# A change to a kernel

A Trainium2 kernel in raw Bass. Each change is traced through the code before it is run; then its result is given, and at the end why.

## The inputs

From the reference program:

~~~python
D_MODEL = 1024
BATCH = 1
SEQ = 512
DEPTH = 1
N_META = 16
CONV_WIDTH = 3
D_CONV = D_MODEL
CONV_GROUPS = 16
SB_HEAD_DIM = 64
SB_HEADS = 16
D_ATTN = SB_HEADS * SB_HEAD_DIM
N_BRANCH = 2
D_IN = 3 * D_CONV + 3 * D_ATTN + N_BRANCH * D_MODEL
D_FF = 2816
Q_BLOCK = 128
RMS_EPS = 1e-6
CHUNK = 64
SSM_WIDTH = 1024
SSM_GROUP = 16
SSM_GROUPS = SSM_WIDTH // SSM_GROUP
SSM_STATE = 64
DT_MIN = 1e-3
DT_MAX = 1e-1
MLA_HEADS = 16
QK_NOPE = 64
QK_ROPE = 32
V_HEAD = 64
Q_LORA = 256
KV_LORA = 256
MLA_WIDTH = MLA_HEADS * V_HEAD
ROPE_BASE = 10000.0
EPS = 1e-6
IN_SPLITS = (SSM_WIDTH, SSM_WIDTH, Q_LORA, KV_LORA, QK_ROPE, MLA_WIDTH, D_MODEL, D_MODEL)
IN_WIDTH = sum(IN_SPLITS)
_drawn_inputs = setup_inputs
def setup_inputs(seed=0):
    out = dict(first_inputs(seed))
    for name, value in second_inputs(seed + 1).items():
        if name != "x":
            out[name + "_2"] = value
    return out
def setup_inputs(seed=0):
    import zlib
    import numpy as np
    out = dict(_drawn_inputs(seed))
    spreads = {}
    factors = {'b_gate': 8.0,
     'b_ada_2': 6.686,
     'g_pre_2': 8.0,
     'ssm_log_dt_2': 34.12,
     'ssm_a_re_2': 64.0,
     'ssm_a_im_2': 24.296,
     'ssm_b_re_2': 36.664,
     'ssm_b_im_2': 37.4,
     'ssm_c_re_2': 35.4,
     'ssm_c_im_2': 37.784,
     'b_glu_2': 62.835,
     'g_q_norm_2': 8.0,
     'g_kv_norm_2': 8.0,
     'g_post_2': 50.31}
    for name, (base, spread) in spreads.items():
        noise = np.random.default_rng([zlib.crc32(name.encode()), seed]).standard_normal(out[name].shape)
        drawn = base * np.exp(spread * noise) if base else spread * noise
        out[name] = __import__('jax').numpy.asarray(drawn.astype(out[name].dtype))
    for name, factor in factors.items():
        out[name] = (out[name] * factor).astype(out[name].dtype)
    return out
~~~

## The kernel

This version passes the check below. Parts that the changes do not touch are left out, as marked.

~~~python
from contextlib import ExitStack
import concourse.bass as bass
from concourse import mybir
import numpy as np
F32 = mybir.dt.float32
F32R = mybir.dt.float32r
I32 = mybir.dt.int32
ALU = mybir.AluOpType
ACT = mybir.ActivationFunctionType
AX = mybir.AxisListType
P = 128
D = 1024
DT = D // P
META = 16
SEQ = 512
L1 = META + SEQ
HALF = L1 // 2
# ... lines 18 to 22 left out
FT = FF // P
# ... lines 24 to 59 left out
SCORE = 1440
# ... lines 61 to 66 left out
GROUPS, GP, NS = 64, 16, 64
SUB = 8
NC = SEQ // SUB
PAIRS = GROUPS // 2
PT_ = PAIRS // DT
GT = GROUPS // DT
LATT = 256 // P
# ... lines 74 to 135 left out
def build(nc, weights, cond, params, tokens, bmat, cmat, positions, out):
    ctx = ExitStack()
    with ctx:
        def sem(name):
            return ctx.enter_context(nc.semaphore(name))
# ... lines 141 to 147 left out
        U = [40960 + UNIT * k for k in range(9)]
# ... lines 149 to 174 left out
        M1 = M0 + 4 * SCORE + 5120
# ... lines 176 to 180 left out
        SQ = sb("SQ", [P, 2, L1], M1 + 12704)
        KS = [KS0, sb("KS1", [P, KPAD], M1 + 12704, F32R)]
        M2 = M1 + 16928
        IDENT = sb("IDENT", [P, P], M2)
        ONES = sb("ONES", [P, P], M2 + 512)
        STAGE = sb("STAGE", [P, 2, P], M2 + 1024)
        NTRI = sb("NTRI", [P, P], M2 + 2048, F32R)
        NONE = sb("NONE", [P, P], M2 + 2560, F32R)
        CR = sb("CR", [P, 16], M2 + 3072)
        CHL = sb("CHL", [P, DT, 2], M2 + 3136, F32R)
        MST = sb("MST", [48, P], M2 + 1024)
        NP = params.shape[1]
        RSTD = sb("RSTD", [P, 8], M2 + 3200)
        PRM = sb("PRM", [P, NP], M2 + 3360)
        M3 = -(-(M2 + 3360 + NP * 4) // 32) * 32
        MB = sb("MB", [P, 24], M3)
        GG = sb("GG", [P, 16], M3 + 96)
        LATER = sb("LATER", [P, 432], M1 + 8480)
        GH = sb("GH", [P, 432], M1 + 8480 + 1728, F32R)
# ... lines 200 to 208 left out
        US = sb("US", [P, GROUPS, NC], V[2])
# ... lines 210 to 222 left out
        assert V[8] + 24576 + 4096 <= M2
        GST = sb("GST", [P, S2], M3 + 160)
        SA1 = sb("SA1", [P, L1], M1 + 4224)
# ... lines 226 to 231 left out
        def places(start, end):
            at = [start]
            def place(name, shape, dt=F32):
                size = 4 * int(np.prod(shape[1:]))
                t = sb(name, shape, at[0], dt)
                at[0] += -(-size // 32) * 32
                assert at[0] <= end, name
                return t
            return place, at
        place, at5 = places(V[5], V[6])
        UT = place("UT", [P, 2, SUB, NC])
        tk0 = place("TK0", [P, GT, P])
        BT = place("BT", [P, 2, PT_ * P])
        BPR = place("BPR", [P, PT_, GP, SUB])
        BPI = place("BPI", [P, PT_, GP, SUB])
        TK = [tk0, sb("TK1", [P, GT, P], V[5])]
        tables_at = U[3] + 2 * FT * SEQ * 4
        assert tables_at + 4 * PAIRS * (4 * 8 + SUB + 1) == M1
        place, _ = places(tables_at, M1)
        WAR_ = place("WAR_", [P, PAIRS, 8])
        WAI = place("WAI", [P, PAIRS, 8])
        WBR = place("WBR", [P, PAIRS, 8])
        WBI = place("WBI", [P, PAIRS, 8])
        PWI = place("PWI", [P, PAIRS, SUB + 1])
        place, _ = places(M3 + 160 + 2048, 212800)
        PWR = place("PWR", [P, PAIRS, SUB + 1])
        MAG, COS, SIN, FR, FI = (place(f"PAR{i}", [P, PAIRS]) for i in range(5))
        place, _ = places(U[4], U[5])
        DTT, LRDT, THETA, TURNS, SINH, ABR, ABI, DEN, PT1, PT2, NUM = (place(f"SM{i}", [P, PAIRS]) for i in range(11))
        TS = place("TS", [P, 2, 4 * PAIRS])
        BM = place("BM", [P, 2, PAIRS, GP])
        C1 = place("C1", [P, PAIRS, GP])
        C2 = place("C2", [P, PAIRS, GP])
        BQ = [place(f"BQ{x}", [P, PAIRS, GP]) for x in range(2)]
        place, _ = places(U[5], U[3] + FT * SEQ * 4)
        RVR = place("RVR", [P, PAIRS, SUB])
        RVI = place("RVI", [P, PAIRS, SUB])
        BQR = [place(f"BQR{k}", [P, PT_, GP, SUB]) for k in range(2)]
        BQI = [place(f"BQI{k}", [P, PT_, GP, SUB]) for k in range(2)]
        BQ_ALIVE = (U[4] - U[3]) // (SEQ * 4)
        assert BQ_ALIVE == 8
        place, _ = places(M1 + 8480, M1 + 8480 + 4 * L1)
        TURN = [place(f"TURN{i}", [P, PAIRS]) for i in range(4)]
# ... lines 275 to 280 stand in the diff
        K1 = place("K1", [P, PT_, SUB + 1, GP])
        K2 = place("K2", [P, PT_, SUB + 1, GP])
# ... lines 283 to 307 stand in the diff
        LKH = place("LKH", [P, LATT * S2], F32R)
        LKL = place("LKL", [P, LATT * S2], F32R)
        place, at9 = places(V[5], V[6])
# ... lines 311 to 315 left out
        place, at10 = places(V[8], M2)
# ... lines 317 to 328 left out
        RC = place("RC", [P, 8])
        R2 = sb("R2", [P, S2], M2 + 1024)
# ... lines 331 to 338 stand in the diff
        Z = nc.alloc_psum_tensor("Z", [P, 1536], F32)
        ZT = nc.alloc_psum_tensor("ZT", [P, 512], F32)
        PTB = [Z[:, 1024:1536], ZT[:]]
        YP = Z[:, 1024:1536]
# ... lines 343 to 369 left out
        sq_done = sem("sq_done")
# ... lines 371 to 373 left out
        r_spread = sem("r_spread")
        xf_ready = sem("xf_ready")
        xh_ready = sem("xh_ready")
        xl_ready = sem("xl_ready")
# ... lines 378 to 426 left out
        pool_step = sem("pool_step")
        cm_landed = sem("cm_landed")
        nci_ready = sem("nci_ready")
        cq_ready = sem("cq_ready")
# ... lines 431 to 436 stand in the diff
        bp_landed = [sem(f"bp_landed{k}") for k in range(2)]
        dd_ready = sem("dd_ready")
# ... lines 439 to 443 left out
        s_ready = sem("s_ready")
        y_done = sem("y_done")
        tk_zeroed = sem("tk_zeroed")
# ... lines 447 to 453 stand in the diff
        up_done = sem("up_done")
        q_top = sem("q_top")
# ... lines 456 to 496 left out
        def _(sp):
# ... lines 498 to 520 left out
            def mix(m):
                for k, row in enumerate((2, 3, 6, 7, 4, 5, 8, 9)):
# ... lines 523 to 549 left out
            stream(N_UP + 8, N_U)
            for m in range(3):
                load_one(N_U + m)
# ... lines 553 to 563 stand in the diff
            def load_us(half):
                for k in range(2):
                    sp.wait_ge(u_stored[k], val(16 * (2 * half + 2)))
                g = slice(half * GROUPS // 2, (half + 1) * GROUPS // 2)
                src = u_dram.rearrange("(g p) j c -> (p j) g c", p=GP)
                sp.dma_start(US[:, g], src[:, g]).then_inc(us_landed[half], 16)
            for m in range(3, DT):
                load_one(N_U + m)
# ... lines 572 to 589 stand in the diff
                load_one(N_SSM + k)
                if k == 0:
                    load_us(0)
                store_u(4 + k)
            def load_kernel(m):
# ... lines 595 to 599 left out
                src = GS[:].rearrange("p (g n) -> p g n", g=GT)
                for j in range(SUB):
                    sp.dma_start(TK[m % 2][j::SUB, :, j * GP:], src[:, :, 0:P - j * GP]).then_inc(tk_landed, 16)
            load_kernel(0)
            load_us(1)
            for m in range(DT):
# ... lines 606 to 610 left out
                if m >= 1 and m + 2 < DT:
                    sp.wait_ge(y_done, m)
# ... lines 613 to 618 stand in the diff
            def store_gate(m):
                m = as_lin(m)
# ... lines 621 to 662 left out
        def _(pe):
            def job(n, t, xh, xl, ready=None, before=0, start=0, half=HALF):
# ... lines 665 to 669 left out
                for k in range(8):
                    w = slice(k * P, (k + 1) * P)
                    if ready is not None:
                        pe.wait_ge(ready, before + k + 1)
                    for i, (ws, xs) in enumerate(((WH, xh), (WH, xl), (WL, xh))):
                        for h in range(2):
                            a = k * L1 + start + h * half
                            mm = pe.matmul(o[:, 512 * h:512 * h + half], ws[:, s, w], xs[:, a:a + half],
                                           start=(k == 0 and i == 0), stop=(k == 7 and i == 2))
                mm.then_inc(job_done, 1)
            def real(n, t):
# ... lines 681 to 683 left out
                for k in range(8):
                    w = slice(k * P, (k + 1) * P)
                    for i, (ws, xs) in enumerate(((WH, XH), (WH, XL), (WL, XH))):
                        mm = pe.matmul(J[t % 2][:, 0:SEQ], ws[:, n % SPLIT, w], xs[:, k * L1 + META:(k + 1) * L1],
                                       start=(k == 0 and i == 0), stop=(k == 7 and i == 2))
                mm.then_inc(job_done, 1)
            def ada(n, width, first, last, before):
# ... lines 691 to 697 left out
                for k in range(tiles):
                    for i, ws in enumerate((WH, WL)):
                        mm = pe.matmul(ZT[0:2, 0:width], CHL[:, k0 + k], ws[:, s, k * width:(k + 1) * width],
# ... lines 701 to 704 left out
            def turn_mod():
                pe.wait_ge(mod_landed, 16)
                pe.transpose(ZT[:, 0:48], MST[:], IDENT[0:48, 0:48]).then_inc(mod_turned, 1)
# ... lines 708 to 722 left out
            def spread(e, width):
# ... lines 724 to 726 left out
                for b in range(n):
                    if width > SEQ:
                        half, at = b // 3, b % 3 * w
                        dst, first = o[:, half, at:at + w], at == 0
                    else:
                        dst, first = o[:, b * w:(b + 1) * w], b == 0
                    mm = pe.matmul(dst, RSTD[0:w, b:b + 1].to_broadcast([w, P]), IDENT[0:w, 0:w],
                                   start=first, stop=True, skip_group_check=True)
                mm.then_inc(r_spread, 1)
# ... lines 736 to 777 left out
            def values(h, t):
# ... lines 779 to 786 left out
                for kt, a, b, c in parts:
                    half = a // HALF
                    at = 512 * half - HALF * half
# ... lines 790 to 830 left out
            job(N_MIX, T_MIX + 1, XH, XL, xl_ready)
# ... lines 832 to 855 left out
            def up(i):
                first = i.reg is None and i.base == 0
                job(N_UP + 2 * i, T_UP + 2 * i, XH, XL, xl_ready if first else None, DT, start=LIVE, half=HALFK)
                real(N_UP + 2 * i + 1, T_UP + 2 * i + 1)
            repeat(pe, FT, 2, up)
            for m in range(DT):
                t = T_DOWN + m
                pe.wait_ge(read_out[slot(t)], nth(t))
                for k in range(FT):
                    b = FT * m + k
                    n, w = N_DOWN + b // 8, slice(b % 8 * P, (b % 8 + 1) * P)
# ... lines 867 to 870 left out
                    for i, (ws, xs) in enumerate(((WH, FH), (WH, FL), (WL, FH))):
                        mm = pe.matmul(J[t % 2][:, 0:SEQ], ws[:, n % SPLIT, w], xs[:, k * SEQ:(k + 1) * SEQ],
# ... lines 873 to 887 left out
            def job2(n, t, xh, xl, ready=None, before=0):
# ... lines 889 to 892 left out
                for k in range(8):
                    w = slice(k * P, (k + 1) * P)
                    if ready is not None:
                        pe.wait_ge(ready, before + k + 1)
                    for i, (ws, xs) in enumerate(((WH, xh), (WH, xl), (WL, xh))):
                        mm = pe.matmul(o[:, 0:S2], ws[:, s, w], xs[:, k * S2:(k + 1) * S2],
# ... lines 899 to 903 left out
            for m in range(DT - 1):
                job2(N_U + m, t_u(m), X2H, X2L, xl_ready if m == 0 else None, 2 * DT)
            def half_rows(x):
                return slice(64 * x, 64 * x + 64)
            def states_in(m):
# ... lines 909 to 911 left out
                for x, b in enumerate((BPR[m % 2], BPI[m % 2])):
                    for pr in range(PT_):
                        mm = pe.transpose(J[t % 2][:, 512 * x + P * pr:512 * x + P * (pr + 1)],
# ... lines 915 to 932 stand in the diff
                pe.wait_ge(us_landed[m // 4], 16)
                for g in range(GT):
                    pr, r = g // 2, half_rows(g % 2)
                    for x in range(2):
                        at = 512 * (m % 2) + PT_ * NC * x + NC * pr
                        mm = pe.matmul(Z[r, at:at + NC], BT[:, x, P * pr + 64 * (g % 2):P * pr + 64 * (g % 2) + 64],
                                       US[:, GT * m + g], start=True, stop=True, skip_group_check=True)
                mm.then_inc(b_done, 1)
            def turn_y(m):
# ... lines 942 to 944 left out
                for i in range(SUB):
                    for x in range(2):
                        r = half_rows(x)
                        mm = pe.matmul(ZT[r, NC * i:NC * (i + 1)], YT[r, i].rearrange("p a q -> p (a q)"), IDENT[r, r],
                                       start=True, stop=True, skip_group_check=True)
# ... lines 950 to 952 left out
            for m in range(DT):
# ... lines 954 to 961 left out
                for a in range(PT_):
                    for g in (a, a + PT_):
# ... lines 964 to 979 stand in the diff
                if k == 0:
                    turn_y(DT - 1)
# ... lines 982 to 988 left out
            pe.wait_ge(xl_ready, 3 * DT + LATT)
            def attend(m):
                n, t, h = N_ATT + 4 * m, T_ATT + 8 * m, 2 * m
                s = n % SPLIT
                def gate(j, first, last):
# ... lines 994 to 998 left out
                    for k in range(first, last):
                        w = slice(k * P, (k + 1) * P)
                        for i, (ws, xs) in enumerate(((WH, X2H), (WH, X2L), (WL, X2H))):
                            mm = pe.matmul(o, ws[:, (n + 2 + j) % SPLIT, w], xs[:, k * S2:(k + 1) * S2],
# ... lines 1003 to 1005 left out
                def up(j, turn, xh, xl):
                    pe.wait_ge(read_out[slot(turn)], nth(turn))
                    for k in range(LATT):
                        w = slice((LATT * j + k) * P, (LATT * j + k + 1) * P)
                        for i, (ws, xs) in enumerate(((WH, xh), (WH, xl), (WL, xh))):
                            mm = pe.matmul(J[turn % 2][:, 0:S2], ws[:, s, w], xs[:, k * S2:(k + 1) * S2],
# ... lines 1012 to 1017 left out
                if m.reg is None and m.base == 0:
                    pe.wait_ge(xl_ready, 3 * DT + 2 * LATT)
# ... lines 1020 to 1022 left out
                def score(u):
# ... lines 1024 to 1026 left out
                    for a, (qs, ks) in enumerate(((Q2H, K2H), (Q2H, K2L), (Q2L, K2H))):
                        mm = pe.matmul(Z[:, 512 * (u % 2):512 * (u % 2) + P * (i + 1)], qs[x][:, P * i:P * (i + 1)],
                                       ks[x][:, 0:P * (i + 1)], start=a == 0, stop=a == 2, skip_group_check=True)
                    mm.then_inc(s_done, 1)
                def turn_weights(u):
# ... lines 1032 to 1035 left out
                    for j in range(i + 1):
                        mm = pe.transpose(PTB[u % 2][:, P * j:P * (j + 1)], PB[:, u % 2, P * j:P * (j + 1)], IDENT[:])
                    mm.then_inc(pt_done, 1)
                def values2(x):
# ... lines 1040 to 1042 left out
                    for j in range(4):
                        for a, (vs, ps) in enumerate(((V2H, PTH), (V2H, PTL), (V2L, PTH))):
                            mm = pe.matmul(J[(t + 6 + x) % 2][:, P * j:S2], vs[:, P * j:P * (j + 1)],
                                           ps[:, j, P * j:], start=(j == 0 and a == 0), stop=(j == 3 and a == 2),
                                           skip_group_check=True)
# ... lines 1048 to 1058 left out
                for k in range(4):
                    mm = pe.transpose(J[(t + 4) % 2][:, P * k:P * (k + 1)], R2[:, P * k:P * (k + 1)], IDENT[:])
                mm.then_inc(v2_turned, 1)
                def z_m(first, last):
                    for k in range(first, last):
                        w = slice(k * P, (k + 1) * P)
                        for i, (ws, xs) in enumerate(((WH, X2H), (WH, X2L), (WL, X2H))):
                            mm = pe.matmul(J[(t + 5) % 2][:, 0:S2], ws[:, (n + 1) % SPLIT, w],
# ... lines 1067 to 1104 left out
        def _(act):
# ... lines 1106 to 1240 left out
            def gates(m):
                n = N_GATE + 4 * m
                first = m.base == 0 and m.reg is None
                for j, g in enumerate((CT, CV)):
# ... lines 1245 to 1268 left out
            for m in range(DT):
# ... lines 1270 to 1275 left out
                if m == 0:
                    act.activation(DTT[:], PRM[:, a_ldt:a_ldt + PAIRS], ACT.Exp).then_inc(trig_out, 1)
# ... lines 1278 to 1308 left out
                act.activation(FH[:, cols(i * SEQ, SEQ)], CT[:, 0:SEQ], ACT.Copy).then_inc(f_hi, 1)
            repeat(act, BQ_ALIVE, 2, up)
# ... lines 1311 to 1317 stand in the diff
                t = T_DOWN + m
                while n < down_slots_after(m):
                    split_hi(n)
                    n += 1
                if m % 4 == 3:
                    act.wait_ge(job_done, val(N_DOWN + FT * (m + 1) // 8))
# ... lines 1324 to 1329 stand in the diff
                q = as_lin(q)
                act.wait_ge(sq_summed, val(q - 1))
# ... lines 1332 to 1343 left out
            def kernel_out(m):
# ... lines 1345 to 1353 left out
                act.activation(GS[:].rearrange("p (r x n) -> p x r n", x=2, n=P),
                               J[(t + 1) % 2][0:GP, :].rearrange("p (x r n) -> p x r n", x=2, n=P), ACT.Copy)\
# ... lines 1356 to 1370 left out
            for m in range(DT):
# ... lines 1372 to 1381 left out
                act.activation(YT[:].rearrange("p i a q -> p a i q"), YP.rearrange("p (a i q) -> p a i q", a=PT_, i=SUB),
# ... lines 1383 to 1394 left out
            for k in range(4):
# ... lines 1396 to 1405 left out
                dst = (LQH, LKH)[k // LATT]
                act.activation(dst[:, k % LATT * S2:(k % LATT + 1) * S2], [CT, VT][k % 2][:, 0:S2], ACT.Copy)\
# ... lines 1408 to 1514 left out
        def _(dve):
            def split_lo(n):
# ... lines 1517 to 1520 left out
                dve.tensor_tensor(WL[:, n % SPLIT, :], WR[:, n % RAW, :], WH[:, n % SPLIT, :].bitcast(F32),
                                  ALU.subtract).then_inc(w_lo, 1)
# ... lines 1523 to 1538 left out
            def rooted(e, width):
                dve.wait_ge(r_spread, val(e + 1))
# ... lines 1541 to 1543 left out
            def normed(src, g, e, r, count, start=0):
                def normed_lo(k):
                    s = slice(k * L1 + start, (k + 1) * L1)
                    dve.wait_ge(xh_ready, val(count * DT + k + 1))
                    low(XL[:, s], [CT, VT][k % 2][:, 0:L1 - start], XH[:, s]).then_inc(xl_ready, 1)
                for m in range(DT):
                    if m >= 2:
                        dve.wait_ge(xl_ready, val(count * DT + m - 1))
# ... lines 1552 to 1711 left out
            def link(ins):
                steps[0] += 1
                ins.then_inc(setup, 1)
                dve.wait_ge(setup, steps[0])
            def mul(o, x, y):
                link(dve.tensor_tensor(o, x, y, ALU.mult))
            def add(o, x, y, op=ALU.add):
                link(dve.tensor_tensor(o, x, y, op))
            def cmul(o_r, o_i, a_r, a_i, b_r, b_i, t1, t2):
                mul(t1, a_r, b_r)
                mul(t2, a_i, b_i)
                add(o_r, t1, t2, ALU.subtract)
                mul(t1, a_r, b_i)
                mul(t2, a_i, b_r)
                add(o_i, t1, t2)
# ... lines 1727 to 1733 left out
            def parameters(part):
# ... lines 1735 to 1740 left out
                if part == 2:
# ... lines 1742 to 1750 left out
                    link(dve.tensor_scalar(NUM[:], ABR[:], 1.0, None, ALU.subtract))
                if part == 3:
# ... lines 1753 to 1758 left out
                    add(FI[:], PT1[:], PT2[:], ALU.subtract)
# ... lines 1760 to 1764 left out
                if part in (4, 5):
                    for k in ((1, 2), (4,))[part - 4]:
                        w = [P, PAIRS, k]
                        t1_, t2_ = (TS[:, x, 0:PAIRS * k].rearrange("p (a b) -> p a b", b=k) for x in range(2))
                        cmul(PWR[:, :, k + 1:2 * k + 1], PWI[:, :, k + 1:2 * k + 1],
                             PWR[:, :, k:k + 1].to_broadcast(w), PWI[:, :, k:k + 1].to_broadcast(w),
# ... lines 1771 to 1785 left out
            def add_normed(f, stride, g, r, count, start):
                for m in range(DT):
                    s = slice(m * L1 + start, (m + 1) * L1)
# ... lines 1789 to 1841 left out
            def low2(m):
                dve.wait_ge(xh_ready, val(2 * DT + m + 1))
                s = slice(m * S2, (m + 1) * S2)
# ... lines 1845 to 1851 stand in the diff
                dve.scalar_tensor_tensor(out=[CT, VT][m % 2][:, 0:S2], in0=r, scalar=GG[:, m:m + 1],
                                         in1=H[:, m * L1 + META:(m + 1) * L1],
                                         op0=ALU.mult, op1=ALU.mult).then_inc(xf_ready, 1)
                if m:
                    low2(m - 1)
# ... lines 1857 to 1871 stand in the diff
                mul(V1[:], br, wc)
                mul(V2[:], bi, ws)
                add(VR[:], V1[:], V2[:])
                mul(V1[:], bi, wc)
                mul(V2[:], br, ws)
                add(VI[:], V1[:], V2[:], ALU.subtract)
                flat = [x[:].rearrange("p a c -> p (a c)") for x in (MT, VR, VI, V1, V2)]
                link(dve.tensor_tensor_scan(flat[3], flat[0], flat[1], 0.0, ALU.mult, ALU.add))
                link(dve.tensor_tensor_scan(flat[4], flat[0], flat[2], 0.0, ALU.mult, ALU.add))
                if positive(m - 1):
# ... lines 1882 to 1891 stand in the diff
                    split_lo(N_U + 3 + m)
                dve.wait_ge(ut_copied, val(m + 1))
# ... lines 1894 to 1901 stand in the diff
                                          PRM[r, a_d:a_d + GROUPS].unsqueeze(2).to_broadcast(w),
                                          ALU.mult).then_inc(dd_ready, 1)
# ... lines 1904 to 1921 left out
            def low_lat(k):
                dve.wait_ge(xh_ready, val(3 * DT + k + 1))
                s = slice(k % LATT * S2, (k % LATT + 1) * S2)
                low((LQL, LKL)[k // LATT][:, s], [CT, VT][k % 2][:, 0:S2], (LQH, LKH)[k // LATT][:, s]).then_inc(xl_ready, 1)
            def latent(first, r):
                for k in range(first, first + LATT):
                    if k >= 2:
                        dve.wait_ge(xl_ready, val(3 * DT + k - 1))
# ... lines 1930 to 2070 left out
            for m in range(DT):
                s = slice(m * S2, (m + 1) * S2)
# ... lines 2073 to 2076 left out
        def _(pool):
            pool.memset(STAGE[:], 1.0).then_inc(zeroed_pool, 1)
            pool.memset(IDENT[:], 1.0).then_inc(zeroed_pool, 1)
# ... lines 2080 to 2083 left out
            pool.affine_select(out=IDENT[:], in_=IDENT[:], compare_op=ALU.is_equal, fill=0.0,
# ... lines 2085 to 2108 left out
            def link(ins):
                steps[0] += 1
                ins.then_inc(pool_step, 1)
                pool.wait_ge(pool_step, steps[0])
            def tt(o, x, y, op=ALU.mult):
                return pool.tensor_tensor(o, x, y, op)
            gather_squares(Q_MIX, SA1, KEPT)
            pool.wait_ge(pow_ready, 1)
            def turned(o_r, o_i, a_r, a_i, b_r, b_i, t1, t2):
                link(tt(t1, a_r, b_r))
                link(tt(t2, a_i, b_i))
                link(tt(o_r, t1, t2, ALU.subtract))
                link(tt(t1, a_r, b_i))
                link(tt(t2, a_i, b_r))
                link(tt(o_i, t1, t2, ALU.add))
            pool.wait_ge(mat_landed, 16)
            wide = [P, PAIRS, GP]
            turned(BQ[0][:], BQ[1][:], FR[:].unsqueeze(2).to_broadcast(wide), FI[:].unsqueeze(2).to_broadcast(wide),
                   BM[:, 0], BM[:, 1], C1[:], C2[:])
            for j in range(SUB):
# ... lines 2129 to 2135 stand in the diff
                rr, ri = (x[:, ps].unsqueeze(2).to_broadcast(w) for x in (RVR, RVI))
                bbr, bbi = (x[:, ps].unsqueeze(3).to_broadcast(w) for x in BQ)
                k1, k2 = (x[:].rearrange("p a q -> p (a q)").rearrange("p (a q j) -> p a q j", a=PT_, q=GP)
# ... lines 2139 to 2141 left out
                link(tt(k1, bbr, rr))
                link(tt(k2, bbi, ri))
                link(tt(BQR[m % 2][:], k1, k2, ALU.subtract))
                pool.dma_start(bp_dram[m, 0], BQR[m % 2][:].rearrange("p a q j -> p (a q j)")).then_inc(bq_stored[m % 2], 16)
                link(tt(k1, bbr, ri))
                link(tt(k2, bbi, rr))
                tt(BQI[m % 2][:], k1, k2, ALU.add).then_inc(bq_ready, 1)
# ... lines 2149 to 2153 left out
            for _ in range(3):
                link(tt(m8, m8, m8))
# ... lines 2156 to 2161 left out
            for number, (wr, wi) in ((3, (WBR, WBI)), (6, (WAR_, WAI))):
                link(pool.memset(wr[:, :, 0:1], 1.0))
                link(pool.memset(wi[:, :, 0:1], 0.0))
                for k in (1, 2, 4):
                    w = [P, PAIRS, k]
                    t1_, t2_ = (TUW[:, x, 0:PAIRS * k].rearrange("p (a b) -> p a b", b=k) for x in range(2))
                    ur, ui = turns[1 + number % 2]
                    turned(wr[:, :, k:2 * k], wi[:, :, k:2 * k],
                           ur.unsqueeze(2).to_broadcast(w), ui.unsqueeze(2).to_broadcast(w),
                           wr[:, :, 0:k], wi[:, :, 0:k], t1_, t2_)
                    if number < 8:
# ... lines 2173 to 2178 stand in the diff
            pool.wait_ge(nci_ready, 1)
            def outputs(m):
                ps = slice(PT_ * m, PT_ * (m + 1))
                w = [P, PT_, SUB + 1, GP]
                pr, pi = (x[:, ps].unsqueeze(3).to_broadcast(w) for x in (PWR, PWI))
                cr, nci = CM[:, 0, ps].unsqueeze(2).to_broadcast(w), NCI[:, ps].unsqueeze(2).to_broadcast(w)
# ... lines 2185 to 2201 stand in the diff
                if m < DT - 1:
                    gather_one(Q_FFN, m, SA1, SEQ)
# ... lines 2204 to 2231 left out
def interleave(*ws):
    return np.concatenate([w[:, None] for w in ws], axis=1)
INV_FREQ = np.tile(np.power(np.float32(10000.0), -np.arange(0, ROPE, 2, dtype=np.float32) / np.float32(ROPE)), 8)
SIGN = np.concatenate([np.full(64, 0.5), np.tile(np.repeat([-1.0, 1.0], 16), 2)]).astype(np.float32)
def kernel(**inputs):
# ... lines 2237 to 2275 left out
    vectors = [
# ... lines 2277 to 2282 left out
        ("ssm_d", np.tile(a["ssm_d_2"].reshape(GROUPS, GP), (1, SUB))),
        ("inv_freq", INV_FREQ), ("sign", SIGN),
    ]
    params, at = [], 0
    for name, vec in vectors:
        params.append(tiles(vec))
        PARAM[name] = at
        at += params[-1].shape[1]
# ... lines 2291 to 2307 left out
~~~

## The check

Each version is built for the chip and then run in the instruction-level simulator with its race detector on. The run must end, and the outputs must be finite and agree with the reference within bounds. A version can fail by a data race, a semaphore race, a deadlock, NaN or inf, wrong values, a read of memory that it has not written, or a refusal by the build. The simulator fills memory that was never written with NaN and refuses most reads of bytes that still belong to an earlier tile. The race detector takes semaphore waits and drains, with what follows from them, as order. Queue order serves between TensorE's matmuls and transposes, except in the row-tile case below; on another engine it does not order a compute instruction's write after an earlier compute instruction's read, whatever the distance. It also counts as data races, when nothing orders them, two engines on one PSUM bank and 32-partition quadrant, reads included; two matmuls from different row tiles of one tiling mode into one bank and quadrant; and two Pool instructions in which different Q7 cores both read or both write the same 16 partitions, the cores being counted from each operand's start partition. A wait on an engine's compute instruction covers its earlier compute instructions. Most reads of SBUF or PSUM bytes last written under another tensor's name are refused, padding included.

## Change 1, to the kernel above

~~~diff
--- before.py
+++ after.py
@@ -275,6 +275,11 @@
         TU1 = place("TU1", [P, PAIRS])
         TU2 = place("TU2", [P, PAIRS])
         TUW = place("TUW", [P, 2, 4 * PAIRS])
+        place, _ = places(M1 + 12704, M2)
+        WQC = place("WQC", [P, PT_, 8, 8])
+        WQS = place("WQS", [P, PT_, 8, 8])
+        WK1 = place("WK1", [P, PT_, 8, 8])
+        WK2 = place("WK2", [P, PT_, 8, 8])
         place, _ = places(U[1], U[2])
         CM = place("CM", [P, 2, PAIRS, GP])
         NCI = place("NCI", [P, PAIRS, GP])
@@ -283,25 +288,22 @@
         CQR = place("CQR", [P, PT_, SUB + 1, GP])
         CQI = place("CQI", [P, PT_, SUB + 1, GP])
         place, at6 = places(V[6], tables_at)
-        BBR = place("BBR", [P, PAIRS, GP])
-        BBI = place("BBI", [P, PAIRS, GP])
+        BBS = place("BBS", [P, GROUPS, GP])
         YT = place("YT", [P, SUB, PT_, GP])
         DD = place("DD", [P, GROUPS, GP])
-        CPR = [place(f"CPR{k}", [P, PT_, SUB + 1, GP]) for k in range(3)]
-        CPI = [place(f"CPI{k}", [P, PT_, SUB + 1, GP]) for k in range(3)]
+        CPS = [place(f"CPS{k}", [P, GT, SUB + 1, GP]) for k in range(3)]
         GS = place("GS", [GP, GT * P])
         BPR = [BPR, place("BPR1", [P, PT_, GP, SUB])]
         BPI = [BPI, place("BPI1", [P, PT_, GP, SUB])]
         place, at7 = places(M1, M2)
-        WC = place("WC", [P, PT_, 8, 8])
-        WS = place("WS", [P, PT_, 8, 8])
+        WC = [place(f"WC{k}", [P, PT_, 8, 8]) for k in range(2)]
+        WS = [place(f"WS{k}", [P, PT_, 8, 8]) for k in range(2)]
         VR = place("VR", [P, PT_, NC])
         VI = place("VI", [P, PT_, NC])
         V1 = place("V1", [P, PT_, NC])
         V2 = place("V2", [P, PT_, NC])
         MT = place("MT", [P, PT_, NC])
-        SR = [place(f"SR{k}", [P, PT_, NC + 1]) for k in range(2)]
-        SI = [place(f"SI{k}", [P, PT_, NC + 1]) for k in range(2)]
+        SS = [place(f"SS{k}", [P, GT, NC + 1]) for k in range(2)]
         place, at8 = places(V[2], V[3])
         LQH = place("LQH", [P, LATT * S2], F32R)
         LQL = place("LQL", [P, LATT * S2], F32R)
@@ -331,8 +333,9 @@
         mod_dram = nc.dram_tensor("mod_dram", (2, 24 * P), F32).ap()
         u_dram = nc.dram_tensor("u_dram", (D, SUB, NC), F32).ap()
         res_dram = nc.dram_tensor("res_dram", (P, DT, S2), F32).ap()
-        cp_dram = nc.dram_tensor("cp_dram", (DT, 2, P, PT_ * (SUB + 1) * GP), F32).ap()
-        bb_dram = nc.dram_tensor("bb_dram", (2, P, PAIRS * GP), F32).ap()
+        cp_dram = nc.dram_tensor("cp_dram", (DT, 2, P // 2, PT_, 2, (SUB + 1) * GP), F32).ap()
+        bb_dram = nc.dram_tensor("bb_dram", (2, P // 2, PAIRS, 2, GP), F32).ap()
+        wt_dram = nc.dram_tensor("wt_dram", (DT, 2, P, PT_ * NC), F32).ap()
         bp_dram = nc.dram_tensor("bp_dram", (DT, 2, P, PT_ * SUB * GP), F32).ap()
         gate_dram = nc.dram_tensor("gate_dram", (DT, P, S2), F32).ap()
         J = [nc.alloc_psum_tensor(f"J{s}", [P, 1024], F32) for s in range(2)]
@@ -431,6 +434,9 @@
         cq_stored = [sem(f"cq_stored{x}") for x in range(2)]
         cp_landed = [sem(f"cp_landed{k}") for k in range(3)]
         bq_ready = sem("bq_ready")
+        wq_ready = sem("wq_ready")
+        wq_stored = [sem(f"wq_stored{x}") for x in range(2)]
+        wt_landed = [sem(f"wt_landed{k}") for k in range(2)]
         bb_stored = sem("bb_stored")
         bb_landed = sem("bb_landed")
         bq_stored = [sem(f"bq_stored{k}") for k in range(2)]
@@ -447,7 +453,6 @@
         tables_ready = sem("tables_ready")
         ygelu = sem("ygelu")
         yt_turned = sem("yt_turned")
-        y_half = sem("y_half")
         yg_ready = sem("yg_ready")
         pos_landed = sem("pos_landed")
         pattern = sem("pattern")
@@ -553,11 +558,14 @@
             sp.wait_ge(h_ready, 2 * DT)
             sp.dma_start(res_dram, H[:].rearrange("p (m t) -> p m t", m=DT)[:, :, META:]).then_inc(res_saved, 16)
             def load_cp(m):
-                for x, dst in enumerate((CPR[m % 3], CPI[m % 3])):
-                    sp.dma_start(dst[:].rearrange("p a i q -> p (a i q)"), cp_dram[m, x]).then_inc(cp_landed[m % 3], 16)
+                sp.dma_start(CPS[m % 3][:].rearrange("p g i q -> p (g i q)"),
+                             cp_dram[m].rearrange("x n a e f -> (x n) (a e f)")).then_inc(cp_landed[m % 3], 16)
             def load_bp(m):
                 for x, dst in enumerate((BPR[m % 2], BPI[m % 2])):
                     sp.dma_start(dst[:].rearrange("p a q j -> p (a q j)"), bp_dram[m, x]).then_inc(bp_landed[m % 2], 16)
+            def load_turns(m):
+                for x, dst in enumerate((WC[m % 2], WS[m % 2])):
+                    sp.dma_start(dst[:].rearrange("p a b c -> p (a b c)"), wt_dram[m, x]).then_inc(wt_landed[m % 2], 16)
             def store_u(m):
                 sp.wait_ge(ut_copied, val(m + 1))
                 sp.dma_start(u_dram[m * P:(m + 1) * P], UT[:, m % 2]).then_inc(u_stored[m % 2], 16)
@@ -572,18 +580,23 @@
                 if m >= 4:
                     store_u(m - 4)
                 if m == 4:
-                    sp.wait_ge(bb_stored, 32)
-                    for x, dst in enumerate((BBR, BBI)):
-                        sp.dma_start(dst[:].rearrange("p a q -> p (a q)"), bb_dram[x]).then_inc(bb_landed, 16)
+                    sp.wait_ge(bb_stored, 64)
+                    sp.dma_start(BBS[:].rearrange("p g q -> p (g q)"),
+                                 bb_dram.rearrange("x n a e q -> (x n) (a e q)")).then_inc(bb_landed, 16)
                 if m in (5, 6):
                     sp.wait_ge(bq_stored[0], 16 * DT)
                     sp.wait_ge(bq_stored[1], 16 * DT)
-                    sp.wait_ge(cq_stored[0], 16 * DT)
-                    sp.wait_ge(cq_stored[1], 16 * DT)
+                    sp.wait_ge(cq_stored[0], 32 * DT)
+                    sp.wait_ge(cq_stored[1], 32 * DT)
                     load_bp(m - 5)
                     load_cp(m - 5)
                 if m == 7:
                     load_cp(2)
+                    sp.wait_ge(wq_stored[0], 16 * DT)
+                    sp.wait_ge(wq_stored[1], 16 * DT)
+                    sp.wait_ge(xl_ready, 3 * DT)
+                    load_turns(0)
+                    load_turns(1)
             sp.wait_ge(res_saved, 16)
             sp.wait_ge(xl_ready, 3 * DT)
             for k in range(4):
@@ -613,6 +626,9 @@
                     load_cp(m + 2)
                 if m + 1 < DT:
                     load_kernel(m + 1)
+                if m + 2 < DT:
+                    sp.wait_ge(s_ready, m + 1)
+                    load_turns(m + 2)
             for n in range(N_SSM + 4 + DT, N_ATT):
                 load_one(n)
             sp.dma_start(POSI[:], positions.partition_broadcast(P)).then_inc(pos_landed, 16)
@@ -915,18 +931,16 @@
                                           b[:, pr].rearrange("p q j -> p (q j)"), IDENT[:])
                 mm.then_inc(bt_turned, 1)
                 pe.wait_ge(read_out[slot(t + 1)], nth(t + 1))
-                pe.wait_ge(cp_landed[m % 3], 32 * (m // 3 + 1))
+                pe.wait_ge(cp_landed[m % 3], 16 * (m // 3 + 1))
                 if m == 0:
                     pe.wait_ge(dd_ready, 2)
-                    pe.wait_ge(bb_landed, 32)
+                    pe.wait_ge(bb_landed, 16)
                 for g in range(GT):
-                    pr, r = g // 2, half_rows(g % 2)
-                    for x, (bb, cp) in enumerate(((BBR, CPR[m % 3]), (BBI, CPI[m % 3]))):
-                        at = 512 * (g % 2) + P * (g // 2)
-                        mm = pe.matmul(J[(t + 1) % 2][0:GP, at:at + P], bb[r, PT_ * m + pr],
-                                       cp[r, pr, 0:SUB].rearrange("p i q -> p (i q)"),
-                                       start=x == 0, stop=False, skip_group_check=True)
-                    mm = pe.matmul(J[(t + 1) % 2][0:GP, at:at + GP], IDENT[r, r.start:r.start + GP], DD[r, GT * m + g],
+                    at = 512 * (g % 2) + P * (g // 2)
+                    pe.matmul(J[(t + 1) % 2][0:GP, at:at + P], BBS[:, GT * m + g],
+                              CPS[m % 3][:, g, 0:SUB].rearrange("p i q -> p (i q)"),
+                              start=True, stop=False, skip_group_check=True)
+                    mm = pe.matmul(J[(t + 1) % 2][0:GP, at:at + GP], IDENT[:, 0:GP], DD[:, GT * m + g],
                                    start=False, stop=True, skip_group_check=True)
                 mm.then_inc(g_done, 1)
                 pe.wait_ge(read_out[slot(t)], nth(t) + 1)
@@ -964,16 +978,11 @@
                         pe.matmul(YP[half_rows(g // PT_), P * a:P * (a + 1)], US[:, GT * m + g], TK[m % 2][:, g],
                                   start=a == 0, stop=False, skip_group_check=True)
                 pe.wait_ge(s_ready, val(m + 1))
-                for odd in range(2):
-                    for x, (cp, st) in enumerate(((CPR[m % 3], SR[m % 2]), (CPI[m % 3], SI[m % 2]))):
-                        for g in (odd, PT_ + 1 - odd, odd + 2, PT_ + 3 - odd):
-                            pr, r, at = g // 2, half_rows(g % 2), P * (g % PT_)
-                            mm = pe.matmul(YP[half_rows(g // PT_), at:at + P], st[r, pr, 0:NC],
-                                           cp[r, pr, 1:SUB + 1].rearrange("p i q -> p (i q)"),
-                                           start=False, stop=x == 1, skip_group_check=True)
-                    if odd == 0:
-                        mm.then_inc(y_half, 1)
-                        pe.wait_ge(y_half, m + 1)
+                for a in range(PT_):
+                    for g in (a, a + PT_):
+                        mm = pe.matmul(YP[half_rows(g // PT_), P * a:P * (a + 1)], SS[m % 2][:, g, 0:NC],
+                                       CPS[m % 3][:, g, 1:SUB + 1].rearrange("p i q -> p (i q)"),
+                                       start=False, stop=True, skip_group_check=True)
                 mm.then_inc(y_done, 1)
             for k in range(4):
                 job2(N_LAT + k, T_LAT + k, X2H, X2L)
@@ -1311,7 +1320,7 @@
             act.wait_ge(bq_ready, DT)
             for k in range(2):
                 act.wait_ge(bq_stored[k], 16 * DT)
-            act.wait_ge(bb_stored, 32)
+            act.wait_ge(bb_stored, 64)
             repeat(act, FT - BQ_ALIVE, 2, lambda i: up(i + BQ_ALIVE))
             n = N_DOWN + SPLIT - 1
             for m in range(DT):
@@ -1324,6 +1333,9 @@
                 else:
                     act.wait_ge(down_done, val(m + 1 - m // 4))
                 act.activation(F2[:, m * SEQ:(m + 1) * SEQ], J[t % 2][:, 0:SEQ], ACT.Copy)
+                if m == 0:
+                    for x in range(2):
+                        act.wait_ge(wq_stored[x], 16 * DT)
                 square(Q_FFN + m, halves(J[t % 2][:, 0:SEQ]), HALFS)
             root(3, SEQ)
             def square2(q, src):
@@ -1845,7 +1857,7 @@
                 dve.scalar_tensor_tensor(out=X2L[:, s], in0=[CT, VT][m % 2][:, 0:S2], scalar=MB[:, m:m + 1],
                                          in1=X2H[:, s].bitcast(F32), op0=ALU.add, op1=ALU.subtract).then_inc(xl_ready, 1)
             for x in range(2):
-                dve.wait_ge(cq_stored[x], 16 * DT)
+                dve.wait_ge(cq_stored[x], 32 * DT)
             for m in range(DT):
                 if m >= 2:
                     dve.wait_ge(xl_ready, val(2 * DT + m - 1))
@@ -1857,15 +1869,14 @@
             low2(DT - 1)
             split_lo(N_U + 3)
             split_lo(N_U + 4)
+            def half_rows(x):
+                return slice(64 * x, 64 * x + 64)
             def states(m):
                 ps = slice(PT_ * m, PT_ * (m + 1))
-                w4 = [P, PT_, 8, 8]
-                cmul(WC[:], WS[:], WAR_[:, ps].unsqueeze(3).to_broadcast(w4), WAI[:, ps].unsqueeze(3).to_broadcast(w4),
-                     WBR[:, ps].unsqueeze(2).to_broadcast(w4), WBI[:, ps].unsqueeze(2).to_broadcast(w4),
-                     VR[:].rearrange("p a (b c) -> p a b c", b=8), VI[:].rearrange("p a (b c) -> p a b c", b=8))
                 link(dve.tensor_copy(MT[:], MAG[:, ps].unsqueeze(2).to_broadcast([P, PT_, NC])))
                 link(dve.memset(MT[:, :, 0:1], 0.0))
-                wc, ws = (x[:].rearrange("p a b c -> p a (b c)") for x in (WC, WS))
+                wc, ws = (x[m % 2][:].rearrange("p a b c -> p a (b c)") for x in (WC, WS))
+                dve.wait_ge(wt_landed[m % 2], 32 * (m // 2 + 1))
                 dve.wait_ge(b_done, val(m + 1))
                 br, bi = (Z[:, 512 * (m % 2) + PT_ * NC * x:512 * (m % 2) + PT_ * NC * (x + 1)]
                           .rearrange("p (a c) -> p a c", a=PT_) for x in range(2))
@@ -1882,10 +1893,13 @@
                     dve.wait_ge(y_done, val(m - 1))
                 mul(VR[:], V1[:], wc)
                 mul(VI[:], V2[:], ws)
-                add(SR[m % 2][:, :, 1:], VR[:], VI[:], ALU.subtract)
+                for e in range(2):
+                    add(SS[m % 2][0:64, e::2, 1:], VR[half_rows(e)], VI[half_rows(e)], ALU.subtract)
                 mul(VR[:], V1[:], ws)
                 mul(VI[:], V2[:], wc)
-                dve.tensor_tensor(SI[m % 2][:, :, 1:], VR[:], VI[:], ALU.add).then_inc(s_ready, 1)
+                add(SS[m % 2][64:P, 0::2, 1:], VR[half_rows(0)], VI[half_rows(0)])
+                dve.tensor_tensor(SS[m % 2][64:P, 1::2, 1:], VR[half_rows(1)], VI[half_rows(1)], ALU.add)\
+                   .then_inc(s_ready, 1)
                 dve.wait_ge(s_ready, m + 1)
             for m in range(DT):
                 if m >= 2:
@@ -1894,8 +1908,7 @@
                 dve.nop().then_inc(read_out[t_u(m) % 2], 1)
                 if m == 1:
                     for k in range(2):
-                        link(dve.memset(SR[k][:, :, 0:1], 0.0))
-                        link(dve.memset(SI[k][:, :, 0:1], 0.0))
+                        link(dve.memset(SS[k][:, :, 0:1], 0.0))
                     for x in range(2):
                         r, w = slice(64 * x, 64 * x + 64), [64, GROUPS, GP]
                         dve.tensor_tensor(DD[r], IDENT[r, 64 * x:64 * x + GP].unsqueeze(1).to_broadcast(w),
@@ -2129,7 +2142,8 @@
                 pool.tensor_copy(RVR[:, :, j], PWR[:, :, SUB - 1 - j])
                 link(pool.tensor_copy(RVI[:, :, j], PWI[:, :, SUB - 1 - j]))
             for x in range(2):
-                pool.dma_start(bb_dram[x], BQ[x][:].rearrange("p a q -> p (a q)")).then_inc(bb_stored, 16)
+                for e in range(2):
+                    pool.dma_start(bb_dram[x, :, :, e], BQ[x][64 * e:64 * e + 64]).then_inc(bb_stored, 16)
             def inputs(m):
                 ps = slice(PT_ * m, PT_ * (m + 1))
                 w = [P, PT_, GP, SUB]
@@ -2173,6 +2187,28 @@
                         square_turn(number)
                     number += 1
             pool.nop().then_inc(tables_ready, 1)
+            def chunk_turns(m):
+                ps = slice(PT_ * m, PT_ * (m + 1))
+                w4 = [P, PT_, 8, 8]
+                ar, ai = (x[:, ps].unsqueeze(3).to_broadcast(w4) for x in (WAR_, WAI))
+                br, bi = (x[:, ps].unsqueeze(2).to_broadcast(w4) for x in (WBR, WBI))
+                link(tt(WK1[:], ar, br))
+                link(tt(WK2[:], ai, bi))
+                if m:
+                    pool.wait_ge(wq_stored[0], 16 * m)
+                tt(WQC[:], WK1[:], WK2[:], ALU.subtract).then_inc(wq_ready, 1)
+                pool.wait_ge(wq_ready, 2 * m + 1)
+                pool.dma_start(wt_dram[m, 0], WQC[:].rearrange("p a b c -> p (a b c)")).then_inc(wq_stored[0], 16)
+                link(tt(WK1[:], ar, bi))
+                link(tt(WK2[:], ai, br))
+                if m:
+                    pool.wait_ge(wq_stored[1], 16 * m)
+                tt(WQS[:], WK1[:], WK2[:], ALU.add).then_inc(wq_ready, 1)
+                pool.wait_ge(wq_ready, 2 * m + 2)
+                pool.dma_start(wt_dram[m, 1], WQS[:].rearrange("p a b c -> p (a b c)")).then_inc(wq_stored[1], 16)
+            pool.wait_ge(r_spread, 3)
+            for m in range(DT):
+                chunk_turns(m)
             pool.wait_ge(job_done, N_DOWN)
             pool.dma_start(CM[:], cmat).then_inc(cm_landed, 16)
             pool.wait_ge(cm_landed, 16)
@@ -2185,17 +2221,21 @@
                 link(tt(K1[:], cr, pr))
                 link(tt(K2[:], nci, pi))
                 if m:
-                    pool.wait_ge(cq_stored[0], 16 * m)
+                    pool.wait_ge(cq_stored[0], 32 * m)
                 tt(CQR[:], K1[:], K2[:], ALU.add).then_inc(cq_ready, 1)
                 pool.wait_ge(cq_ready, 2 * m + 1)
-                pool.dma_start(cp_dram[m, 0], CQR[:].rearrange("p a i q -> p (a i q)")).then_inc(cq_stored[0], 16)
+                for e in range(2):
+                    pool.dma_start(cp_dram[m, 0, :, :, e], CQR[64 * e:64 * e + 64].rearrange("p a i q -> p a (i q)"))\
+                        .then_inc(cq_stored[0], 16)
                 link(tt(K1[:], nci, pr))
                 link(tt(K2[:], cr, pi))
                 if m:
-                    pool.wait_ge(cq_stored[1], 16 * m)
+                    pool.wait_ge(cq_stored[1], 32 * m)
                 tt(CQI[:], K1[:], K2[:], ALU.subtract).then_inc(cq_ready, 1)
                 pool.wait_ge(cq_ready, 2 * m + 2)
-                pool.dma_start(cp_dram[m, 1], CQI[:].rearrange("p a i q -> p (a i q)")).then_inc(cq_stored[1], 16)
+                for e in range(2):
+                    pool.dma_start(cp_dram[m, 1, :, :, e], CQI[64 * e:64 * e + 64].rearrange("p a i q -> p a (i q)"))\
+                        .then_inc(cq_stored[1], 16)
             outputs(0)
             for m in range(1, DT):
                 outputs(m)
~~~

### Trace

1. Hunks in order.
 - Scratch WQC, WQS, WK1, WK2 appears at M1+12704.
 - BBR/BBI become BBS, CPR/CPI become CPS[3], WC/WS double, and SR/SI become SS[2].
 - cp_dram and bb_dram are reshaped, and wt_dram is new.
 - Semaphores wq_ready, wq_stored[2] and wt_landed[2] are added; y_half goes.
 - SP: load_cp is one DMA, load_turns is new, and the counts become 64 and 32*DT.
 - PE: G and Y products use all 128 rows, and cp_landed steps by 16.
 - ACT: waits bb_stored 64, and wq_stored at m == 0.
 - DVE: waits cq_stored 32*DT, drops the cmul, and writes SS by halves.
 - Pool: split stores, and chunk_turns.

2. Space. BBS is 64*16*4 = 4096 B, equal to BBR plus BBI (2048 each). CPS is 3*8*9*16*4 = 13824 B, equal to six tiles of 2304. The M1 area holds WC 2048, WS 2048, five tiles of 1024, and SS 2*8*65*4 = 4160, in all 13376 of 16928. The scratch is 4*1024 = 4096 in 4224. All fit.

3. Layout. Old partition 64e+n, pair a, must become row 64x+n, group 2a+e. `bb_dram[x, :, :, e]` has shape (64, 32, 16), and so has `BQ[x][64 * e:64 * e + 64]`. The reload "x n a e q -> (x n) (a e q)" puts x, n on rows and 2a+e on groups. For C, `cp_dram[m, 0, :, :, e]` is (64, 4, 144) against the source's (64, 4, 144), and the load gives GT*144 per row. Group g = 2*pr + parity matches the old g//2 and g%2.

4. Store counts. bb_stored takes 4*16 = 64, and both printed waiters ask for 64. cq_stored[x] takes 32 per m; Pool waits 32*m before rewriting CQR or CQI, when exactly m pairs have been issued, so no later DMA can fill the count. SP and DVE wait 256. cp_landed[m%3] gets 16 per load: m = 0 waits 16, m = 4 waits 32, m = 7 waits 48. Slot (m+2)%3 is reloaded after y_done m, thus after y(m-1), its last reader. These counts agree.

5. chunk_turns internals. WK1 and WK2 are linked before use. WQC is rewritten only after wq_stored[0] >= 16*m; for m = 0 there is no earlier DMA. The second product rewrites WK1 after wq_ready >= 2m+1, which covers the reader of WK1; the next trip follows wq_ready >= 2m+2. WAR_ and WBR come from linked Pool instructions. Every operand is SBUF and starts at partition 0, so each Q7 core keeps its own 16 partitions, as the Trainium skill's GPSIMD page maps them.

6. Does WQC collide with SQ or KS1, which share M1+12704? `pool.wait_ge(r_spread, 3)` means that spread number 2 has finished. The spread reads RSTD, made from the summed squares, so earlier SQ use and the block-one PE work issued before it precede it. The next SQ writer printed is `square(Q_FFN + m, ...)`; ACT waits 16*DT on both wq_stored first. All sixteen stores have then read their source. Lines of the FFN body are partly left out; nothing printed uses that area between.

7. Could that ACT wait hang? Pool's chunk_turns needs only spread 2 and its own DMAs. Pool already had to wait job_done N_DOWN right after, and FFN jobs need the normalised input, so the spread does not depend on later Pool work. No cycle.

8. load_turns. SP waits both wq_stored 128, then xl_ready 24, then writes WC[0..1] and WS[0..1] at M1..M1+4096. The norm's scratch use ends before xl_ready 24. SP already waited ut_copied 4 in store_u(3), and had the xl_ready wait a few lines later, so nothing new blocks. In the loop, s_ready m+1 precedes load_turns(m+2): slot m%2 was read by states(m), whose last use of wc and ws is a linked mul. wt_landed[k] gains 32 per load: m = 0 waits 32, m = 5 waits 96, m = 7 waits 128. Does the s_ready wait stall SP in a cycle? states(m) needs b_done m+1, turns m and y(m-2), fed by loads issued earlier; load_kernel(m+1) stands before the wait. Closed.

9. SS writes. Real: SS[0:64, e::2, 1:] from VR and VI rows 64e, shape [64, 4, 64] on all sides. Imaginary: rows 64:128 from the two halves likewise. Is the partition shift 64 to 0 a hazard? Both inputs start in one quadrant, so the hang condition in the Trainium skill's VectorE page, two SBUF inputs in different quadrants, is not met; that page treats a differing output quadrant only as a held instruction. Each add is linked before VR is rewritten, and the last raises s_ready, once per m. Column 0 is set by memset on all 128 rows at m == 1.

10. SS[1] spans M1+11296..13376 and touches SQ and WQC bytes. DVE's memset follows the X2 norm, whose squares come after ACT's wq_stored wait, so old readers are finished. Overwriting SS[m%2] follows y_done val(m-1), meaning y(m-2) is done. Later LAT jobs come after y on the PE queue, and their squares wait for those jobs.

11. PE kernel product. For each g, start=True with K = 128 sums both x halves, replacing two K = 64 matmuls. A start clears the bits of the whole bank in the quadrants it writes, but the earlier group's IDENT addition is already issued; data stays. IDENT[:, 0:GP] against DD[:, g] selects rows 0..15, which hold the diagonal d; rows 64..79 of DD meet zeros of IDENT. DD's two halves are waited by dd_ready 2.

12. PE output. With lhsT SS[:, g, 0:64] and rhs CPS[:, g, 1:9], 64 rows by 128 columns land in the same YP slices as the US products, accumulated with start=False. Removing y_half removed the order between 64-row tiles; all rows are now one 128-row tile, so the row-tile conflict has no pair left. Arithmetic pairs SR with CQR and SI with CQI as before.

13. Weighing: counts, layouts, lifetimes and signs agree. The riskiest new access is the Pool scratch over SQ, closed by `act.wait_ge(wq_stored[x], 16 * DT)` and the r_spread wait. What remains open is unseen use of M1 bytes. The forecast is that the version passes.

Verdict before the run: it passes the check (chance of passing: 83 in 100).

### Result

The version passed the check. It also gave the right result on a Trainium2 chip.

## Why change 1 passed

A near version failed with a data race:

~~~text
RaceCondition: Single-core race (core 0)
WRITE(WK1_176) without proper synchronization with prior op READ(SQ_82) which is PE instruction #5611, but this WRITE is only synchronized with PE instructions through #5494.
Prior Instruction I-3423 :  PE Matmult wait:S[sq_done]>=24 out=[dt.float32@Z_set+1024:[[1536, 86], [1, 1]]] in=[dt.float32@ONES_85_set:[[128, 128], [1, 1]], dt.float32@SQ_82_set+528:[[1056, 128], [1, 86]]] start_tensor_calc=False stop_tensor_calc=True tile_size=(128, 128) tile_position=(0, 0) 
[cut]
~~~

From that version to this one:

~~~diff
--- before.py
+++ after.py
@@ -1321,5 +1321,5 @@
             for k in range(2):
                 act.wait_ge(bq_stored[k], 16 * DT)
-            act.wait_ge(bb_stored, 32)
+            act.wait_ge(bb_stored, 64)
             repeat(act, FT - BQ_ALIVE, 2, lambda i: up(i + BQ_ALIVE))
             n = N_DOWN + SPLIT - 1
@@ -1858,5 +1858,5 @@
                                          in1=X2H[:, s].bitcast(F32), op0=ALU.add, op1=ALU.subtract).then_inc(xl_ready, 1)
             for x in range(2):
-                dve.wait_ge(cq_stored[x], 16 * DT)
+                dve.wait_ge(cq_stored[x], 32 * DT)
             for m in range(DT):
                 if m >= 2:
@@ -2207,4 +2207,5 @@
                 pool.wait_ge(wq_ready, 2 * m + 2)
                 pool.dma_start(wt_dram[m, 1], WQS[:].rearrange("p a b c -> p (a b c)")).then_inc(wq_stored[1], 16)
+            pool.wait_ge(r_spread, 3)
             for m in range(DT):
                 chunk_turns(m)
~~~

The scratch most easily breaks over `SQ`. Both it and `SQ` start at M1+12704. Each scratch tile is 4·8·8·4 = 1024 bytes, so `WK1` covers M1+14752 to 15776. `SQ` slot 1 starts 528·4 = 2112 bytes in, at M1+14816, so the two overlap.

In the near version `link(tt(WK1[:], ar, br))` ran with no wait that covered an earlier reader of `SQ`. The message names that reader: PE #5611, a matmul reading `SQ_82_set+528`, which is slot 1, after `S[sq_done]>=24`, while Pool was ordered with PE only through #5494. 24 is 3·DT, so this is likely the sum of norm number 2.

`pool.wait_ge(r_spread, 3)` closes it. `mm.then_inc(r_spread, 1)` fires once per spread, on PE, and a spread reads `RSTD`. By the check's rule a wait on an engine's compute instruction covers its earlier compute instructions, so the wait also covers #5611. The lines that call the sum and the spread are left out; their order is inferred from this data flow and agrees with the run.

The other end is held by `act.wait_ge(wq_stored[x], 16 * DT)`, which stands before `square(Q_FFN + m, ...)`. No run shows what happens without that wait (not run).

The trace in hindsight. Step 6 decided it: it named `SQ` under the scratch and closed it with the `r_spread` wait and ACT's `wq_stored` wait, which the near version's race confirms for the first.

No printed line and neither run shows a step of the trace to be false; step 9's "at m == 1" agrees with the code's `if m == 1:`.

Step 6's order of sum before spread, and step 8's "norm's scratch use ends before xl_ready 24", rested on left-out lines. The pass, with no race reported, settles both for the simulator, along with step 13's "unseen use of M1 bytes".

To carry over. When scratch for one engine is placed over a buffer that another engine reads, find that buffer's last earlier reader and check that a wait before the first scratch write covers it, then check that the buffer's next writer waits for the scratch's last reader.
